# A change to a kernel

A Trainium2 kernel in raw Bass. Each change is traced through the code before it is run; then its result is given, and at the end why.

## The inputs

From the reference program:

~~~python
D_MODEL = 1024
BATCH = 1
SEQ = 1024
DEPTH = 2
GRID_W = 64
CTX_LEN = 256
HEAD_DIM = 64
BLOCK = 128
EPS = 1e-6
ROPE_BASE = 10000.0
DIFF_HEADS = 4
DIFF_V = 2 * HEAD_DIM
SWA_Q_HEADS = 8
SWA_KV_HEADS = 2
SWA_GROUP = SWA_Q_HEADS // SWA_KV_HEADS
WINDOW = 128
MLA_HEADS = 8
MLA_Q_LORA = 512
MLA_KV_LORA = 256
MLA_NOPE = 64
MLA_ROPE = 32
MLA_QK = MLA_NOPE + MLA_ROPE
MLA_V = 64
NA_HEADS = 8
NA_ROWS_MAX = 8
NA_COLS = 16
D_FF = 4 * D_MODEL
N_EVEN = (DEPTH + 1) // 2
N_ODD = DEPTH // 2
EVEN_SPLITS = (DIFF_HEADS * 2 * HEAD_DIM, DIFF_HEADS * 2 * HEAD_DIM, DIFF_HEADS * DIFF_V,
               SWA_Q_HEADS * HEAD_DIM, SWA_KV_HEADS * HEAD_DIM, SWA_KV_HEADS * HEAD_DIM)
ODD_SPLITS = (MLA_Q_LORA, MLA_KV_LORA, MLA_ROPE,
              NA_HEADS * HEAD_DIM, NA_HEADS * HEAD_DIM, NA_HEADS * HEAD_DIM)
EVEN_IN = sum(EVEN_SPLITS)
ODD_IN = sum(ODD_SPLITS)
MIX_OUT = DIFF_HEADS * DIFF_V + SWA_Q_HEADS * HEAD_DIM
kernel_name = 'hybrid_diffusion_prefix_trunk'
~~~

The reference program's inputs, by name, type and shape:

~~~text
x: float32 [1, 1024, 1024]
c: float32 [1, 1024]
ctx: float32 [1, 256, 1024]
c_ctx: float32 [1024]
ada_w: float32 [2, 1024, 6144]
ada_b: float32 [2, 6144]
norm1_g: float32 [2, 1024]
norm2_g: float32 [2, 1024]
w_out: float32 [2, 1024, 1024]
mlp_w1: float32 [2, 1024, 4096]
mlp_w2: float32 [2, 4096, 1024]
ev_w_in: float32 [1, 1024, 2304]
diff_q_g: float32 [1, 64]
diff_k_g: float32 [1, 64]
diff_lam: float32 [1, 4, 64]
diff_subln_g: float32 [1, 128]
swa_q_g: float32 [1, 64]
swa_k_g: float32 [1, 64]
swa_sink: float32 [1, 8]
od_w_in: float32 [1, 1024, 2336]
mla_qa_g: float32 [1, 512]
mla_kva_g: float32 [1, 256]
mla_wq_up: float32 [1, 512, 768]
mla_wkv_up: float32 [1, 256, 1024]
mla_q_g: float32 [1, 96]
mla_k_g: float32 [1, 96]
na_q_g: float32 [1, 64]
na_k_g: float32 [1, 64]
na_rpb: float32 [1, 8, 15, 31]
~~~

## The kernel

This version passes the check below. Parts that the changes do not touch are left out, as marked.

~~~python
from collections import namedtuple
from contextlib import ExitStack, contextmanager
import math
import numpy as np
import concourse.bass as bass
from concourse import mybir
ALU = mybir.AluOpType
ACT = mybir.ActivationFunctionType
AX = mybir.AxisListType
F32 = mybir.dt.float32
F32R = mybir.dt.float32r
P = 128
D_MODEL = 1024
KT = D_MODEL // P
SEQ = 1024
CTX = 256
TOK = SEQ + CTX
NT = TOK // P
LT = SEQ // P
GRID_W = 64
HD = 64
EPS = 1e-6
MASKED = -2.0 ** 100
DIFF_HEADS = 4
# ... lines 25 to 29 left out
NA_HEADS, NA_COLS, NA_ROWS = 8, 16, 8
RPB_R, RPB_C = 2 * NA_ROWS - 1, 2 * NA_COLS - 1
# ... lines 32 to 47 stand in the diff
    out = {}
    def rope(rot):
# ... lines 50 to 60 left out
        return np.ascontiguousarray(both.reshape(2, NT, P, rot).transpose(2, 0, 1, 3))
# ... lines 62 to 65 left out
    before, after = np.where(c >= q, 0, MASKED), np.where(c <= q, 0, MASKED)
    out["wmask"] = np.stack([before, after], 1).astype(np.float32)
    out["wband"] = np.stack([after.T, np.zeros((P, P)), before.T], 1).astype(np.float32)
# ... lines 69 to 72 left out
    out["cmaskT"] = np.tile(col.T, (2, 2))
# ... lines 74 to 77 left out
    out["rmask"] = np.ascontiguousarray(np.stack([first, last, first.T, last.T], 1))
    return out
# ... lines 80 to 85 stand in the diff
        self.rstd = sb("rstd", [P, TOK])
        self.mods = sb("mods", [P, 2, 6, KT, 2])
# ... lines 88 to 92 left out
        self.ps = st.enter_context(nc.psum_tensor("ps", [P, 8, 512], F32))
# ... lines 94 to 103 left out
        self.hT = [dram(f"hT{i}", [NT, P, 2, KT, P]) for i in range(2)]
        self.mix = [dram(f"mix{i}", [TOK, D_MODEL]) for i in range(2)]
        self.bias = dram("rpb_bias", [GRID_W, NA_HEADS * RPB_R, GRID_W])
        self.biasT = dram("rpb_biasT", [GRID_W, RPB_R + 1, NA_HEADS, GRID_W])
def opening(k):
# ... lines 109 to 115 stand in the diff
        HF = HALF // P
        N_HALVES = 2 * 6 * D_MODEL // HALF
# ... lines 118 to 133 left out
        TB, CB, AB = 0, 4, 6
        xin_sem, aw_sem = (s.xin0, s.xin1, s.xin2, s.xin3), (s.aw0, s.aw1, s.aw2)
        steps = [("x", t) for t in range(XB)]
        for n in range(N_HALVES):
            steps += [("ada", n)] + [("x", t) for t in (XB + 2 * n, XB + 2 * n + 1) if t < NT]
# ... lines 139 to 144 stand in the diff
                sp.dma_start(rows[16:32, :], i["norm1_g"].rearrange("l (k p) -> (l k) p", p=P)).then_inc(s.rows, 16)
                sp.dma_start(rows[32:48, :], i["norm2_g"].rearrange("l (k p) -> (l k) p", p=P)).then_inc(s.rows, 16)
                sp.dma_start(brows[:], i["ada_b"].rearrange("l (k p) -> (l k) p", p=P)).then_inc(s.rows, 16)
                for what, n in steps:
                    if what == "x":
                        if n >= XB:
                            sp.wait_ge(s.xTd, n - XB + 1)
                        sp.dma_start(xin[:, n % XB], x_rows[n] if n < LT else ctx_rows[n - LT]).then_inc(xin_sem[n % XB], 16)
                    else:
                        if n >= WB:
                            sp.wait_ge(s.wlo, n - WB + 1)
                        c = (n % 2) * HALF
                        sp.dma_start(aw[:, n % WB], ada_w[n // 12, n // 2 % 6, :, :, c:c + HALF]).then_inc(aw_sem[n % WB], 16)
# ... lines 158 to 200 left out
            def _(act):
                act.wait_ge(s.cols, 2)
                nc.scalar.activation(tmp[:], cols[:, 0:16], ACT.Exp, scale=-1.0).then_inc(s.neg, 1)
                def rows_out(n):
                    act.wait_ge(s.ada, n + 1)
                    if n >= 2:
                        act.wait_ge(s.colT, n - 1)
                    nc.scalar.copy(mrow[:, n % 2], k.ps[0:4, AB + n % 2, :]).then_inc(s.rowcp, 1)
                for what, n in steps:
                    if what == "x":
                        act.wait_ge(s.xTd, n + 1)
                        nc.scalar.copy(k.xT[:, 0:4, n * P:(n + 1) * P],
                                       k.ps[:, TB + 2 * (n % 2), :].rearrange("p (f q) -> p f q", q=P)).then_inc(s.xcpA, 1)
                    else:
                        act.wait_ge(aw_sem[n % WB], 16 * (n // WB + 1))
                        if n >= 2:
                            act.wait_ge(s.ada, n - 1)
                        nc.scalar.copy(awh[:, n % 2], aw[:, n % WB]).then_inc(s.whi, 1)
                        if n:
                            rows_out(n - 1)
                rows_out(N_HALVES - 1)
            @block.vector
            def _(dve):
# ... lines 224 to 273 left out
                modulation(N_HALVES - 2)
# ... lines 275 to 285 stand in the diff
                    if f >= 2:
                        act.wait_ge(s.acc, f - 1)
                    nc.scalar.activation(sq[:, f % 2, 0:n_tok], k.xT[:, f, 0:n_tok], ACT.Square).then_inc(s.sq, 1)
                act.wait_ge(s.sum, 1)
                for c, (c0, n) in enumerate(chunks):
                    nc.scalar.activation(k.rstd[:, c0:c0 + n], k.ps[:, c, 0:n], ACT.Sqrt, bias=k.eps[:],
                                         scale=1.0 / D_MODEL).then_inc(s.root, 1)
            @block.vector
            def _(dve):
                for f in range(KT):
                    dve.wait_ge(s.sq, f + 1)
                    if f == 0:
                        nc.vector.tensor_copy(acc[:, 0:n_tok], sq[:, 0, 0:n_tok]).then_inc(s.acc, 1)
                    else:
                        dve.wait_ge(s.acc, f)
                        nc.vector.tensor_tensor(acc[:, 0:n_tok], acc[:, 0:n_tok], sq[:, f % 2, 0:n_tok],
                                                ALU.add).then_inc(s.acc, 1)
                for c, (c0, n) in enumerate(chunks):
                    dve.wait_ge(s.root, c + 1)
                    nc.vector.reciprocal(k.rstd[:, c0:c0 + n], k.rstd[:, c0:c0 + n])
            @block.tensor
            def _(pe):
                pe.wait_ge(s.acc, KT)
                for c, (c0, n) in enumerate(chunks):
                    mm = pe.matmul(k.ps[:, c, 0:n], k.ones[:], acc[:, c0:c0 + n], start=True, stop=True)
                mm.then_inc(s.sum, 1)
def wait_then_store(sp, sem, value, begun):
    sp.wait_ge(sem, value)
    sp.sem_inc(begun, 1)
class Unit:
    def __init__(self, c0, width, heads=0, gain=None, gain_scale=1.0, rope=False, dst=None, base=0, v=0, v_dst=None,
                 latents=False):
        self.c0, self.width, self.heads, self.gain, self.gain_scale = c0, width, heads, gain, gain_scale
        self.rope, self.dst, self.base, self.v, self.v_dst, self.latents = rope, dst, base, v, v_dst, latents
def project(k, name, layer, w_in, col0, n_cols, units, keeps_h):
    nc = k.nc
    U = len(units)
    jobs = [(t, j) for t in range(NT) for j in range(U) if t < LT or not units[j].latents]
    N = len(jobs)
    first_of = [min(n for n in range(N) if jobs[n][0] == t) for t in range(NT)]
    last_of = [max(n for n in range(N) if jobs[n][0] == t) for t in range(NT)]
# ... lines 327 to 333 left out
    RAW, LAG, MB, TB = 6, 2, 4, 4
    v_width = max(u.v for u in units)
    def turned_after(n):
        return [n - LAG] if n - LAG in nth_head else []
# ... lines 338 to 344 stand in the diff
        raw = sb("wraw", [P, RAW, 512])
        h = sb("hfull", [P, KT, P]) if keeps_h else None
        hb = sb("hb", [P, 2, 2, KT, P], F32R)
        sq, y = sb("sqh", [P, 512]), sb("yh", [P, 2, 512])
# ... lines 349 to 354 left out
        rope = sb("rope", [P, 2, NT, HD]) if ropes else None
        turns = {j: sb(f"turns{j}", [P, 2, NT, HD]) for j in hu if ropes}
# ... lines 357 to 359 left out
        hs, hl, qd, vd = (s.hs0, s.hs1), (s.hl0, s.hl1), (s.qd0, s.qd1), (s.vd0, s.vd1)
        def h_tile(t):
            return f32(hb[:, t % 2].rearrange("p a f q -> p (a f q)"))
# ... lines 363 to 368 stand in the diff
                    sp.dma_start(h_tile(t), h_dram[t]).then_inc(hl[t % 2], 16)
                def store_h(t):
                    sp.wait_ge(s.h, t + 1)
                    sp.dma_start(h_dram[t], h_tile(t)).then_inc(hs[t % 2], 16)
                def store_heads(n):
                    t, u, x = jobs[n][0], units[jobs[n][1]], nth_head[n]
                    sp.wait_ge(s.tc, x + 1)
                    dst = u.dst[u.base:u.base + u.heads].rearrange("h r q -> r h q")
# ... lines 377 to 381 left out
                if not keeps_h:
# ... lines 383 to 406 left out
                for p in range(2):
# ... lines 408 to 410 left out
                    if keeps_h:
                        sp.wait_ge(hs[p], 16 * NT // 2)
            @block.tensor
            def _(pe):
                def products(n):
# ... lines 416 to 429 left out
                    for f in range(KT):
# ... lines 431 to 433 left out
                        pe.matmul(o, hb[:, t % 2, 0, f], wl[:, f, c], start=False, stop=False)
                        mm = pe.matmul(o, hb[:, t % 2, 1, f], wh[:, f, c], start=False, stop=(f == KT - 1))
# ... lines 436 to 449 left out
                for m in rest:
# ... lines 451 to 468 stand in the diff
                        act.wait_ge(wr[x % RAW], 16 * (x // RAW + 1))
                        nc.scalar.copy(wh[:, f, u.c0:u.c0 + u.width], raw[:, x % RAW, 0:u.width]).then_inc(s.whi, 1)
                def squares(n):
# ... lines 472 to 475 left out
                    nc.scalar.activation(sq[:, 0:u.heads * HD], k.ps[:, n % MB, 0:u.heads * HD], ACT.Square).then_inc(s.sq, 1)
                    act.wait_ge(s.red, x + 1)
                    nc.scalar.activation(rs[:, 0:u.heads], rs[:, 0:u.heads], ACT.Sqrt, bias=k.eps[:],
                                         scale=1.0 / HD).then_inc(s.root, 1)
                def high_part(n):
# ... lines 481 to 484 left out
                    nc.scalar.copy(qh[:, x % 2, 0:H, 0], y[:, x % 2, 0:H * HD].rearrange("p (h d) -> p h d", d=HD)).then_inc(s.hi, 1)
                def values(n):
# ... lines 487 to 490 left out
                    nc.scalar.copy(vst[:, x % 2, 0:u.v], k.ps[:, n % MB, u.heads * HD:u.heads * HD + u.v]).then_inc(s.vc, 1)
                def stage_heads(n):
                    u, x = units[jobs[n][1]], nth_head[n]
                    act.wait_ge(s.tr, x + 1)
                    if x >= 2:
                        act.wait_ge(qd[x % 2], 16 * (x // 2))
# ... lines 497 to 517 stand in the diff
            def _(dve):
                def split_h(t):
                    dve.wait_ge(s.ht, t + 1)
                    nc.vector.tensor_tensor(hb[:, t % 2, 1], h[:], f32(hb[:, t % 2, 0]), ALU.subtract).then_inc(s.h, 1)
# ... lines 522 to 532 left out
                def heads(n, before):
# ... lines 534 to 538 left out
                    dve.wait_ge(s.sq, me)
                    nc.vector.tensor_reduce(rs[:, 0:H], v3(sq), AX.X, ALU.add).then_inc(s.red, 1)
                    if before is not None:
                        low_part(before)
                    dve.wait_ge(s.root, me)
# ... lines 544 to 562 left out
                if keeps_h:
                    split_h(0)
                cut(0)
                before = None
                for n, (t, j) in enumerate(jobs):
                    if t == 0 and j + 1 < U:
                        cut(j + 1)
                    if n == 0:
                        if ropes:
                            dve.wait_ge(s.tab, 3 * len(hu))
                        else:
                            dve.wait_ge(s.gains, 16 * len(hu))
                            scaled = 0
                            for g in hu:
                                if units[g].gain_scale != 1.0:
# ... lines 578 to 591 stand in the diff
            def _(pool):
                def base(t):
# ... lines 594 to 596 left out
                    nc.gpsimd.tensor_tensor(h[:], k.xT[:, :, q], k.rstd[:, q].unsqueeze(1).broadcast_to([P, KT, P]),
                                            ALU.mult).then_inc(s.base, 1)
                def turning_tables(j, scaled):
# ... lines 600 to 603 left out
                    nc.gpsimd.tensor_tensor(turns[j][:, 0], rope[:, 0], gain[j][:].unsqueeze(1).broadcast_to([P, NT, HD]),
# ... lines 605 to 622 left out
class Rank:
    def __init__(self, col0, rank, extra, rank_gain, w_up, heads_gain, gain_scale, base, values):
        self.rank, self.extra, self.col0, self.rank_gain, self.w_up = rank, extra, col0, rank_gain, w_up
        self.heads_gain, self.gain_scale, self.base, self.values = heads_gain, gain_scale, base, values
        self.width, self.up = rank + extra, w_up.shape[1]
def project_low_rank(k, name, layer, w_in, q, kv):
    nc = k.nc
    H, D, R = MLA_HEADS, MLA_QK, MLA_ROPE
    ranks = (q, kv)
    jobs = [(t, r) for t in range(NT) for r in (0, 1) if r or t < LT]
    N = len(jobs)
    last_of = [max(n for n in range(N) if jobs[n][0] == t) for t in range(NT)]
    first_of = [min(n for n in range(N) if jobs[n][0] == t) for t in range(NT)]
# ... lines 636 to 641 left out
    nth_slice = {x: n for n, x in enumerate(slices)}
    RAW, LAG = 3, 2
# ... lines 644 to 650 stand in the diff
        wl = [sb(f"wl{r}", [P, KT, x.width], F32R) for r, x in enumerate(ranks)]
        uh = [sb(f"uh{r}", [P, RT[r], x.up], F32R) for r, x in enumerate(ranks)]
        ul = [sb(f"ul{r}", [P, RT[r], x.up], F32R) for r, x in enumerate(ranks)]
        raw = sb("raw", [P, RAW, 1024])
        hb = sb("hb", [P, 2, 2, KT, P], F32R)
# ... lines 656 to 661 left out
        sq, y = sb("sqh", [P, H, D]), sb("yh", [P, H, D])
# ... lines 663 to 669 left out
        rope = k.rstd[:, 0:2 * NT * R].rearrange("p (c t r) -> p c t r", c=2, t=NT)
# ... lines 671 to 676 left out
            return n * 4 + b + 1
# ... lines 678 to 683 stand in the diff
                    sp.dma_start(f32(hb[:, t % 2].rearrange("p a f q -> p (a f q)")), h_dram[t]).then_inc(hl[t % 2], 16)
# ... lines 685 to 690 left out
                def store(n):
                    t, r = jobs[n]
                    for b in range(4):
                        sp.wait_ge(s.tc, batch(n, b))
                        dst = k.qkC[ranks[r].base + 2 * b:ranks[r].base + 2 * b + 2].rearrange("h a r q -> r (h a) q")
# ... lines 696 to 719 left out
                for sem in qd:
                    sp.wait_ge(sem, 16 * N)
                sp.wait_ge(s.vd, 16 * len(value_jobs))
            @block.tensor
            def _(pe):
# ... lines 725 to 765 left out
                def turn_heads(n, batches):
                    if batches[0] == 0:
                        pe.wait_ge(s.lo, n + 1)
                    for b in batches:
                        if n or b >= 2:
                            pe.wait_ge(s.tc, batch(n, b - 2))
                        for x in range(4):
                            mm = pe.matmul(k.ps[0:D, TB + b % 2, x * P:(x + 1) * P], qh[:, n % 2, 2 * b + x // 2, x % 2], k.identr[:],
                                           start=True, stop=True)
                        mm.then_inc(s.tr, 1)
                products(0)
                for n in range(N + LAG):
                    if n < N:
                        turn_low(n)
                    if n >= LAG:
# ... lines 781 to 790 stand in the diff
                    r, f, up = slices[x]
                    act.wait_ge(wr[x % RAW], 16 * (x // RAW + 1))
                    dst = uh[r][:, f] if up else wh[r][:, f]
                    nc.scalar.copy(dst, raw[:, x % RAW, 0:ranks[r].up if up else ranks[r].width]).then_inc(s.whi, 1)
                def low_rank(n):
                    x = ranks[jobs[n][1]]
                    act.wait_ge(s.mm, n + 1)
                    if x.values:
# ... lines 799 to 803 left out
                        nc.scalar.copy(kr[:, v % 2], own).then_inc(s.kr, 1)
# ... lines 805 to 814 left out
                def stage_low(n):
# ... lines 816 to 819 left out
                    nc.scalar.copy(lowT[:, :, 0:rt], k.ps[:, LB:LB + 2].rearrange("p a (f q) -> p a f q", q=P)[:, :, 0:rt]).then_inc(s.atc, 1)
                def heads(n):
# ... lines 822 to 824 left out
                    if ranks[jobs[n][1]].values:
                        v = nth_value[n]
                        up3 = ups.rearrange("p (h d) -> p h d", d=MLA_NOPE + MLA_V)
                        nc.scalar.activation(sq[:, :, 0:MLA_NOPE], up3[:, :, 0:MLA_NOPE], ACT.Square).then_inc(s.sqd, 1)
                        if v:
                            act.wait_ge(s.vd, 16 * v)
                        nc.scalar.copy(vst[:].rearrange("p (h d) -> p h d", d=MLA_V), up3[:, :, MLA_NOPE:]).then_inc(s.vc, 1)
                    else:
                        nc.scalar.activation(sq[:], ups[:, 0:H * D].rearrange("p (h d) -> p h d", d=D), ACT.Square).then_inc(s.sqd, 1)
                def roots(n):
# ... lines 835 to 840 left out
                    nc.scalar.activation(rs[:], rs[:], ACT.Sqrt, bias=bias, scale=1.0 / D).then_inc(s.root, 1)
                def high_part(n):
# ... lines 843 to 846 left out
                    nc.scalar.copy(qh[:, n % 2, :, 0], y[:]).then_inc(s.hi, 1)
                def stage_heads(n, batches):
                    for b in batches:
                        act.wait_ge(s.tr, batch(n, b))
                        if n:
                            act.wait_ge(qd[b], 16 * n)
                        nc.scalar.copy(stage[:, b], k.ps[0:D, TB + b % 2].rearrange("p (x q) -> p x q", q=P)).then_inc(s.tc, 1)
# ... lines 854 to 858 left out
                for n in range(N + LAG):
# ... lines 860 to 864 left out
                    if n >= LAG:
                        stage_heads(n - LAG, (0, 1))
                    if 0 < n <= N:
# ... lines 868 to 878 stand in the diff
                    r, f, up = slices[x]
# ... lines 880 to 900 left out
                def heads(n):
# ... lines 902 to 907 left out
                    nc.vector.tensor_reduce(rs[:], sq[:, :, 0:w], AX.X, ALU.add).then_inc(s.red, 1)
                    dve.wait_ge(s.root, me)
# ... lines 910 to 952 left out
            def _(pool):
                pool.wait_ge(s.ropec, 16)
                pool.wait_ge(s.gains, 64)
                v4 = lambda ap: ap.rearrange("p (a b d) -> p a b d", a=2, b=2)
                for n in value_jobs:
                    t, v = jobs[n][0], nth_value[n]
                    a, u, done = kturn[:, 0], kturn[:, 1], kturn[:, 2]
                    pool.wait_ge(s.kr, v + 1)
                    if v:
                        pool.wait_ge(s.rk, v)
                    nc.gpsimd.tensor_tensor(a, kr[:, v % 2], gain[1][:, MLA_NOPE:D], ALU.mult).then_inc(s.ka, 1)
                    pool.wait_ge(s.ka, v + 1)
                    for b in range(2):
                        nc.gpsimd.tensor_tensor(v4(u)[:, :, b], v4(a)[:, :, 1 - b], v4(rope[:, 1, t])[:, :, b], ALU.mult).then_inc(s.ku, 1)
                    pool.wait_ge(s.ku, 2 * v + 2)
                    nc.gpsimd.tensor_tensor(a, a, rope[:, 0, t], ALU.mult).then_inc(s.kc, 1)
                    pool.wait_ge(s.kc, v + 1)
                    if v:
                        pool.wait_ge(s.kx, v)
                    nc.gpsimd.tensor_tensor(done, a, u, ALU.add).then_inc(s.rk, 1)
class BiasSpread:
    NAMES = "zero rows rowsR wide wideR turned bias"
    HR = NA_HEADS * RPB_R
    def __init__(self, k, rpb):
        self.k, self.rpb = k, rpb
    def tiles(self, sb):
# ... lines 979 to 1007 left out
class Piece:
    def __init__(self, q, runs, masks=(), bias=None):
        self.q, self.masks, self.bias = q, masks, bias
        self.tiles, self.mm, col = [], [], 0
        for key, n in runs:
            for c in range(0, n, P):
                self.tiles.append(((key + c) // P, min(P, n - c)))
            while n:
                m = min(n, 512 - col % 512)
                if self.mm and self.mm[-1][0] + self.mm[-1][2] == col and self.mm[-1][1] + self.mm[-1][2] == key and col % 512:
                    self.mm[-1] = (self.mm[-1][0], self.mm[-1][1], self.mm[-1][2] + m)
                else:
                    self.mm.append((col, key, m))
                col, key, n = col + m, key + m, n - m
        self.width = col
# ... lines 1023 to 1044 left out
class Step:
    def __init__(self, block, key, q, n, first, last):
        self.block, self.key, self.q, self.n, self.first, self.last = block, key, q, n, first, last
def steps_of_head(pieces):
    seen = [[t for t, _ in u.tiles] for u in pieces]
    out, blocks = [], []
    for b, q0 in enumerate(range(0, len(pieces), 4)):
        tiles = range(q0, min(q0 + 4, len(pieces)))
# ... lines 1053 to 1059 left out
def attend(k, name, pieces, heads, load_head, parts, v_width, mix, mix_col, sink=None, bias=None, beside=None):
# ... lines 1061 to 1072 left out
    OB, TB = 6, 7
# ... lines 1074 to 1085 left out
    def after(later):
        return [b for b in range(BLOCKS) if last_step[b] + later >= V]
# ... lines 1088 to 1094 stand in the diff
        q_sb = sb("q", [rows, 2, 2 if parts == "three" else 1, TOK], F32R)
        k_sb = sb("k", [rows, 2, 2, TOK], F32R)
        v_sb = sb("v", [P, 2, NT, v_width + 1])
        pt_sb = sb("pt", [P, PT, BANK])
        diag = sb("diag", [P, BLOCKS, 4, P], F32R)
        negmax = sb("nm", [P, BLOCKS, 4], F32R if sink is not None else F32)
# ... lines 1101 to 1103 left out
        if sink is not None:
# ... lines 1105 to 1107 left out
        if bias is not None:
# ... lines 1109 to 1127 left out
        def rough_added(p, u):
            out = [(c, P, wmask[:, m]) for m, c in u.masks]
            if u.bias:
                e0, n, edge = u.bias
                flat = b_sb[:, p].rearrange("p e c -> p (e c)")
                c, end = CTX, CTX + n * GRID_W
# ... lines 1134 to 1138 left out
                if edge:
                    out += [(CTX, P, rmask[:, 0]), (end - P, P, rmask[:, 1])]
            return out
        def added(p, t):
            out = []
            if t.key < LT and sink is not None:
                e = t.q - t.key + 1
                out.append((t.q, t.n, wband[:, e:e + t.n].rearrange("p e q -> p (e q)")))
            if t.key < LT and bias is not None:
# ... lines 1148 to 1152 left out
                        out.append((q, 1, rmask[:, 2 if t.key < q else 3]))
            return out
# ... lines 1155 to 1160 stand in the diff
                    sp.dma_start(sinks[:], sink.unsqueeze(0).broadcast_to([P, heads])).then_inc(s.tab, 16)
                if bias is not None:
# ... lines 1163 to 1165 left out
                def fetch(i, p, free):
                    if bias is not None:
# ... lines 1168 to 1173 left out
                def pair(i, first, last):
# ... lines 1175 to 1179 left out
                    for p in range(2):
# ... lines 1181 to 1184 left out
                        sp.dma_start(dst, o_sb[:, p]).then_inc(s.st0 if p == 0 else s.st1, 16)
# ... lines 1186 to 1190 left out
                sp.wait_ge(s.st0, 16 * PAIRS)
                sp.wait_ge(s.st1, 16 * PAIRS)
            @block.tensor
            def _(pe):
                if tables:
                    pe.wait_ge(s.rt, 1 if sink is None else 2)
# ... lines 1197 to 1297 left out
            def _(dve):
# ... lines 1299 to 1342 left out
                def result(i, b, first):
# ... lines 1344 to 1355 left out
                    if not first and b % NB == 0:
                        dve.wait_ge(s.st0 if p == 0 else s.st1, i * 16)
# ... lines 1358 to 1375 left out
            def _(pool):
                if beside is not None:
                    beside.on_gpsimd(s, pool)
def stacked_loader(qk, q_base, k_index, v_dram, v_index, v_width, n_q):
    def load(sp, i, p, places, _, sem):
# ... lines 1381 to 1385 left out
        sp.dma_start(f32(q_sb[:, 0, 0:n_q]), one(h + q_base)[:, 0:n_q]).then_inc(sem, 16)
        for part in range(2):
            for half in range(2):
                sp.dma_start(f32(k_sb[half * HD:(half + 1) * HD, part]), one(kh)[part * HD:(part + 1) * HD]).then_inc(sem, 16)
        sp.dma_start(v_sb, v_dram.rearrange("(t p) d -> p t d", p=P)[:, :, bass.ds(vh * v_width, v_width)]).then_inc(sem, 16)
    return load
def parts_loader(k):
    def load(sp, i, p, places, _, sem):
# ... lines 1394 to 1398 left out
        sp.dma_start(f32(q_sb[:, :, 0:SEQ]), one(h)[:, :, 0:SEQ]).then_inc(sem, 16)
        sp.dma_start(f32(k_sb), one(h + MLA_HEADS)).then_inc(sem, 16)
        sp.dma_start(v_sb, k.vC.rearrange("(t p) d -> p t d", p=P)[:, :, bass.ds(h * MLA_V, MLA_V)]).then_inc(sem, 16)
    return load
def bias_loader(k):
    def load(sp, i, p, place, placeT, sem):
        first_row = (i * 2 + p) * RPB_R + 1
        for q in range(2):
            sp.dma_start(place[q * GRID_W:(q + 1) * GRID_W],
                         k.bias[:, bass.ds(first_row - q, 2 * NA_ROWS - 2)]).then_inc(sem, 16)
            for key in range(2):
                first = 1 + q - key
                rows = k.biasT[:, first:first + 2 * NA_ROWS - 2].rearrange("k (d two) h c -> k d two h c", two=2)[:, :, 0]
                sp.dma_start(placeT[key * GRID_W:(key + 1) * GRID_W, :, q * GRID_W:(q + 1) * GRID_W],
                             rows[:, :, bass.ds(i * 2 + p, 1)].squeeze(2)).then_inc(sem, 16)
    return load
def attend_diff(k, name, ins):
    nc = k.nc
# ... lines 1417 to 1423 stand in the diff
        k_sb = sb("k", [P, 2, 2, 2, TOK], F32R)
        v_sb = sb("v", [P, 2, NT, DV])
        e_sb = sb("e", [P, 3, 2, TOK])
        pt_sb = sb("pt", [P, 2, NT, P])
# ... lines 1428 to 1432 left out
        TB, OB = 6, 7
# ... lines 1434 to 1439 left out
        def turns(v):
            return -(-len(pieces[v % NQ].tiles) // 4)
        def turn_nth(i, v, c):
            return i * sum(turns(x) for x in range(V)) + sum(turns(x) for x in range(v)) + c + 1
        N = PAIRS * V
# ... lines 1445 to 1447 left out
            return (i * V + v) % 3
# ... lines 1449 to 1454 stand in the diff
                    hd = i * 2 + p
                    for m in range(2):
                        sp.dma_start(f32(q_sb[:, p, m]), k.qkA[hd * 2 + m]).then_inc(sem, 16)
                        for part in range(2):
                            for half in range(2):
                                sp.dma_start(f32(k_sb[half * HD:(half + 1) * HD, p, m, part]),
                                             k.qkA[8 + hd * 2 + m, part * HD:(part + 1) * HD]).then_inc(sem, 16)
                    sp.dma_start(v_sb[:, p], k.vA.rearrange("(t p) d -> p t d", p=P)[:, :, hd * DV:(hd + 1) * DV]).then_inc(sem, 16)
                fetch(0, 0)
                fetch(0, 1)
                for i in range(PAIRS):
                    for p in range(2):
# ... lines 1467 to 1470 left out
                        sp.dma_start(dst, o_sb[:, p]).then_inc(s.st0 if p == 0 else s.st1, 16)
                sp.wait_ge(s.st0, 16 * PAIRS)
                sp.wait_ge(s.st1, 16 * PAIRS)
            @block.tensor
            def _(pe):
# ... lines 1476 to 1487 left out
                def turn(i, v, c):
# ... lines 1489 to 1495 left out
                    mm.then_inc(s.T, 1)
# ... lines 1497 to 1523 left out
            def _(act):
                act.wait_ge(s.lr, 1)
                nc.scalar.activation(lsum[:], lsum[:], ACT.Exp).then_inc(s.le, 1)
                def exps(i, v, m):
                    i, v = i + v // V, v % V
                    act.wait_ge(s.mx, map_nth(i, v, m))
                    if m == 0 and (i or v >= 3):
                        j, x = unit(i * V + v - 3)
                        act.wait_ge(s.T, turn_nth(j, x, turns(x) - 1))
# ... lines 1533 to 1535 left out
                def evacuate(i, v, c):
                    act.wait_ge(s.T, turn_nth(i, v, c))
# ... lines 1538 to 1556 left out
            def _(dve):
# ... lines 1558 to 1581 left out
                def result(i, v):
# ... lines 1583 to 1586 left out
                    if i and v % NQ == 0:
                        dve.wait_ge(s.st0 if p == 0 else s.st1, i * 16)
# ... lines 1589 to 1604 left out
def out_project(k, name, layer, n_tok, w_out, subln=None):
    nc = k.nc
    nt = n_tok // P
# ... lines 1608 to 1614 stand in the diff
        rows = sb("rows", [P, RB, D_MODEL])
        oh, ol = sb("oh", [P, KT, n_tok], F32R), sb("ol", [P, KT, n_tok], F32R)
        raw = sb("raw", [P, 2, KT, P])
        wh, wl = sb("wh", [P, 2, KT, P], F32R), sb("wl", [P, 2, KT, P], F32R)
        if subln is not None:
            sq, rs, gain = sb("sq", [P, 512]), sb("rs", [P, 2, DIFF_HEADS]), sb("gain", [P, P])
        rows_in = (s.in0, s.in1, s.in2, s.in3)
        w_dram = w_out.rearrange("(f p) (n c) -> n p f c", p=P, c=P)
# ... lines 1623 to 1628 stand in the diff
                    if t >= RB:
                        sp.wait_ge(s.T, t - RB + 1)
                    sp.dma_start(rows[:, t % RB], k.mix[layer][t * P:(t + 1) * P]).then_inc(rows_in[t % RB], 16)
                def pair(i, first, last):
                    for p in range(2):
                        if not first:
                            wait_then_store(sp, s.wlo, i * 2 + p - 1, s.g2)
                        sp.dma_start(raw[:, p], w_dram[bass.ds(i * 2 + p, 1)].squeeze(0)).then_inc(s.wr0 if p == 0 else s.wr1, 16)
                walk(sp, KT // 2, pair)
            @block.tensor
            def _(pe):
                for t in range(nt):
                    if subln is None:
# ... lines 1642 to 1649 left out
                    mm.then_inc(s.T, 1)
# ... lines 1651 to 1665 left out
            def _(act):
                def roots(t):
# ... lines 1668 to 1670 left out
                    nc.scalar.activation(sq[:], rows[:, t % RB, 0:512], ACT.Square).then_inc(s.sqa, 1)
                    act.wait_ge(s.red, t + 1)
                    nc.scalar.activation(rs[:, t % 2], rs[:, t % 2], ACT.Sqrt, bias=k.eps[:], scale=1.0 / P).then_inc(s.root, 1)
                if subln is not None:
                    roots(0)
                for t in range(nt):
                    if subln is not None and t + 1 < nt:
                        roots(t + 1)
                    act.wait_ge(s.T, t + 1)
                    nc.scalar.copy(oh[:, :, t * P:(t + 1) * P],
                                   k.ps[:, 2 * (t % 3):2 * (t % 3) + 2].rearrange("p b (f q) -> p (b f) q", q=P)).then_inc(s.hi, 1)
                def pair(i, first, last):
                    for p in range(2):
# ... lines 1684 to 1686 left out
                        nc.scalar.copy(wh[:, p], raw[:, p]).then_inc(s.whi, 1)
                walk(act, KT // 2, pair)
            @block.vector
            def _(dve):
# ... lines 1691 to 1694 left out
                def norm(t):
# ... lines 1696 to 1698 left out
                    nc.vector.tensor_reduce(rs[:, t % 2], heads(sq[:]), AX.X, ALU.add).then_inc(s.red, 1)
                    dve.wait_ge(s.root, t + 1)
# ... lines 1701 to 1741 left out
def mlp(k, name, layer, n_tok, w1, w2):
    nc = k.nc
    chunks = token_chunks(n_tok)
# ... lines 1745 to 1751 stand in the diff
        gh, gl = sb("gh", [P, F, n_tok], F32R), sb("gl", [P, F, n_tok], F32R)
# ... lines 1753 to 1763 left out
            return e - 2 if (e >= F + 2 or 2 <= e < F) else e - U + (F - 2 if e < F else KT - 2)
# ... lines 1765 to 1770 stand in the diff
                            wait_then_store(sp, s.wlo, nth(c, e - 2), s.tick)
                        src = w1_dram[bass.ds(c, 1), e].squeeze(0) if e < F else w2_dram[bass.ds(c, 1), e - F].squeeze(0)
                        sp.dma_start(raw[:, e % 2, 0:places(e)[2]], src).then_inc(s.wr0 if e % 2 == 0 else s.wr1, 16)
                walk(sp, C, chunk)
# ... lines 1775 to 1802 left out
            def _(act):
                def cut(c, e, first):
# ... lines 1805 to 1808 left out
                    nc.scalar.copy(wh[:, e % 2], raw[:, e % 2, 0:nf]).then_inc(s.whi, 1)
# ... lines 1810 to 1830 left out
            def _(dve):
# ... lines 1832 to 1843 left out
                def chunk(c, first, last):
                    for e in range(U):
# ... lines 1846 to 1849 left out
                        if e < F:
                            me = c * F + e + 1
                            dve.wait_ge(s.relu, me)
                            nc.vector.tensor_tensor(g[:], g[:], g[:], ALU.mult).then_inc(s.sq, 1)
                            dve.wait_ge(s.sq, me)
# ... lines 1855 to 1862 left out
            def _(pool):
                for f in range(KT):
                    for c, (c0, n) in enumerate(chunks):
                        if f:
                            pool.wait_ge(s.h, (f - 1) * SB + c + 1)
                        nc.gpsimd.tensor_tensor(g[:, c0:c0 + n], k.xT[:, f, c0:c0 + n], k.rstd[:, c0:c0 + n],
# ... lines 1869 to 1875 stand in the diff
            @block.tensor
            def _(pe):
                for t in range(LT):
                    if t >= 2:
                        pe.wait_ge(s.cp0, t - 1)
                        pe.wait_ge(s.cp1, t - 1)
                    for f in range(KT):
                        mm = pe.transpose(k.ps[:, 2 * (t % 2) + f // 4, (f % 4) * P:(f % 4 + 1) * P],
                                          k.xT[:, f, t * P:(t + 1) * P], k.ident[:])
                    mm.then_inc(s.T, 1)
            @block.scalar
            def _(act):
                for t in range(LT):
                    act.wait_ge(s.T, t + 1)
                    if t >= 2:
                        act.wait_ge(s.st0 if t % 2 == 0 else s.st1, 16 * (t // 2))
                    nc.scalar.copy(rows[:, t % 2, 0:512], k.ps[:, 2 * (t % 2)]).then_inc(s.cp0, 1)
            @block.vector
            def _(dve):
                for t in range(LT):
                    dve.wait_ge(s.T, t + 1)
                    if t >= 2:
                        dve.wait_ge(s.st0 if t % 2 == 0 else s.st1, 16 * (t // 2))
# ... lines 1899 to 1904 stand in the diff
                    sp.dma_start(out[t], rows[:, t % 2]).then_inc(s.st0 if t % 2 == 0 else s.st1, 16)
                sp.wait_ge(s.st0, 16 * LT // 2)
                sp.wait_ge(s.st1, 16 * LT // 2)
def trunk(nc, out, **ins):
    with ExitStack() as st:
        k = Core(nc, st, ins, out)
# ... lines 1911 to 1913 left out
        project(k, "pa", 0, ev, 0, 1024, [
            Unit(0, 512, 8, ins["diff_q_g"][0], HD ** -0.5, True, k.qkA, 0),
            Unit(512, 512, 8, ins["diff_k_g"][0], 1.0, True, k.qkA, 8)], keeps_h=True)
        project(k, "pb", 0, ev, 1024, 1280, [
            Unit(512, 512, 8, ins["swa_q_g"][0], HD ** -0.5, True, k.qkB, 0),
            Unit(1024, 256, 2, ins["swa_k_g"][0], 1.0, True, k.qkB, 8, v=128, v_dst=k.vB),
            Unit(0, 512, v=512, v_dst=k.vA)], keeps_h=False)
# ... lines 1921 to 1929 left out
        project(k, "pd", 1, od, MLA_QL + MLA_KVL + MLA_ROPE, 1536, [
            Unit(0, 512, 8, ins["na_q_g"][0], HD ** -0.5, False, k.qkD, 0, latents=True),
            Unit(512, 512, 8, ins["na_k_g"][0], 1.0, False, k.qkD, 8),
            Unit(1024, 512, v=512, v_dst=k.vD)], keeps_h=True)
# ... lines 1934 to 1941 left out
        out_project(k, "o1", 1, SEQ, ins["w_out"][1])
# ... lines 1943 to 1948 stand in the diff
    import concourse.bacc as _bacc
# ... lines 1950 to 1961 left out
~~~

## The check

Each version is built for the chip and then run in the instruction-level simulator with its race detector on. The run must end, and the outputs must be finite and agree with the reference within bounds. A version can fail by a data race, a semaphore race, a deadlock, NaN or inf, wrong values, a read of memory that it has not written, or a refusal by the build. The simulator fills memory that was never written with NaN and refuses most reads of bytes that still belong to an earlier tile.

## Change 1, to the kernel above

~~~diff
--- before.py
+++ after.py
@@ -32,16 +32,27 @@
 PADW = 2 * GRID_W - 1
 def f32(ap):
     return ap.bitcast(F32)
-@contextmanager
-def phase(nc, name, sems):
-    with ExitStack() as st:
-        s = namedtuple("Semaphores", sems)(*[st.enter_context(nc.semaphore(f"{name}_{n}")) for n in sems.split()])
+class Phases:
+    def __init__(self, nc):
+        self.nc, self.before = nc, None
+    @contextmanager
+    def phase(self, name, sems):
+        st = ExitStack()
+        s = namedtuple("Semaphores", sems)(*[st.enter_context(self.nc.semaphore(f"{name}_{n}")) for n in sems.split()])
         yield s
-        with nc.Block() as block:
+        if self.before is not None:
+            self.before[0].close()
+        self.before = (st, s)
+    def clear_before(self, sp):
+        if self.before is not None:
+            for sem in self.before[1]:
+                sp.sem_clear(sem)
+    def end(self):
+        with self.nc.Block() as block:
             @block.sync
             def _(sp):
-                for sem in s:
-                    sp.sem_clear(sem)
+                self.clear_before(sp)
+        self.before[0].close()
 def token_chunks(n):
     return [(c, min(512, n - c)) for c in range(0, n, 512)]
 def shape_constants():
@@ -80,6 +91,7 @@
 class Core:
     def __init__(self, nc, st, ins, out):
         self.nc, self.ins, self.out = nc, ins, out
+        self.phases = Phases(nc)
         def sb(name, shape, dt=F32):
             return st.enter_context(nc.sbuf_tensor(name, shape, dt))
         self.xT = sb("xT", [P, KT, TOK])
@@ -109,7 +121,7 @@
     nc, i = k.nc, k.ins
     names = ("consts rows rowsT cols ones neg e1 inv silu sh sl xin0 xin1 xin2 xin3 xTd xcpA xcpD "
              "aw0 aw1 aw2 whi wlo ada rowcp colT m1 modd m0")
-    with phase(nc, "open", names) as s, ExitStack() as st:
+    with k.phases.phase("open", names) as s, ExitStack() as st:
         def sb(name, shape, dt=F32):
             return st.enter_context(nc.sbuf_tensor(name, shape, dt))
         HALF = D_MODEL // 2
@@ -139,6 +151,7 @@
         with nc.Block() as block:
             @block.sync
             def _(sp):
+                k.phases.clear_before(sp)
                 sp.dma_start(k.ident[:], i["ident"]).then_inc(s.consts, 16)
                 sp.dma_start(rows[0:8, :], i["c"].rearrange("b (k p) -> (b k) p", p=P)).then_inc(s.rows, 16)
                 sp.dma_start(rows[8:16, :], i["c_ctx"].rearrange("(k p) -> k p", p=P)).then_inc(s.rows, 16)
@@ -275,11 +288,14 @@
                 modulation(N_HALVES - 1)
 def norm_stats(k, name, n_tok):
     nc = k.nc
-    with phase(nc, name, "sq acc sum root") as s, ExitStack() as st:
+    with k.phases.phase(name, "sq acc sum root") as s, ExitStack() as st:
         sq = st.enter_context(nc.sbuf_tensor(f"{name}_sq", [P, 2, TOK], F32))
         acc = st.enter_context(nc.sbuf_tensor(f"{name}_acc", [P, TOK], F32))
         chunks = token_chunks(n_tok)
         with nc.Block() as block:
+            @block.sync
+            def _(sp):
+                k.phases.clear_before(sp)
             @block.scalar
             def _(act):
                 for f in range(KT):
@@ -338,7 +354,7 @@
     rest = [n for n in head_jobs if n + LAG >= N]
     names = ("gains scaled ropec base fmod ht h hs0 hs1 hl0 hl1 wr0 wr1 wr2 wr3 wr4 wr5 whi wlo mm sq red y root ri u w yf hi lo "
              "tr tc qd0 qd1 vc vd0 vd1 tab")
-    with phase(nc, name, names) as s, ExitStack() as st:
+    with k.phases.phase(name, names) as s, ExitStack() as st:
         def sb(nm, shape, dt=F32):
             return st.enter_context(nc.sbuf_tensor(f"{name}_{nm}", shape, dt))
         wh, wl = sb("wh", [P, KT, n_cols], F32R), sb("wl", [P, KT, n_cols], F32R)
@@ -363,6 +379,7 @@
         with nc.Block() as block:
             @block.sync
             def _(sp):
+                k.phases.clear_before(sp)
                 def fetch_h(t):
                     if t >= 2:
                         sp.wait_ge(s.mm, last_of[t - 2] + 1)
@@ -451,18 +468,20 @@
                     turn(m)
             @block.scalar
             def _(act):
-                def modulate(t):
-                    act.wait_ge(s.base, t + 1)
+                def modulate(t, tiles):
+                    if tiles[0] == 0:
+                        act.wait_ge(s.base, t + 1)
                     w = 0 if t < LT else 1
-                    for f in range(KT):
+                    for f in tiles:
                         a = nc.scalar.activation(h[:, f], h[:, f], ACT.Identity, scale=k.mods[:, layer, 1, f, w:w + 1],
                                                  bias=k.mods[:, layer, 0, f, w:w + 1])
-                    a.then_inc(s.fmod, 1)
-                    act.wait_ge(s.fmod, t + 1)
-                    if t >= 2:
-                        act.wait_ge(s.mm, last_of[t - 2] + 1)
-                        act.wait_ge(hs[t % 2], 16 * (t // 2))
-                    nc.scalar.copy(hb[:, t % 2, 0], h[:]).then_inc(s.ht, 1)
+                    if tiles[-1] == KT - 1:
+                        a.then_inc(s.fmod, 1)
+                        act.wait_ge(s.fmod, t + 1)
+                        if t >= 2:
+                            act.wait_ge(s.mm, last_of[t - 2] + 1)
+                            act.wait_ge(hs[t % 2], 16 * (t // 2))
+                        nc.scalar.copy(hb[:, t % 2, 0], h[:]).then_inc(s.ht, 1)
                 def cut(j):
                     for f in range(KT):
                         x, u = j * KT + f, units[j]
@@ -497,21 +516,25 @@
                     nc.scalar.copy(stage[:, x % 2, 0:u.heads],
                                    k.ps[:, TB + 2 * (x % 2):TB + 2 * (x % 2) + 2].rearrange("p b (g q) -> p (b g) q", q=P)[:, 0:u.heads]).then_inc(s.tc, 1)
                 if keeps_h:
-                    modulate(0)
+                    modulate(0, range(KT))
                 cut(0)
+                if keeps_h:
+                    modulate(1, range(KT // 2))
                 for n, (t, j) in enumerate(jobs):
                     if t == 0 and j + 1 < U:
                         cut(j + 1)
-                    if keeps_h and n == first_of[t] and t + 1 < NT:
-                        modulate(t + 1)
                     if units[j].v:
                         values(n)
                     if units[j].heads:
                         squares(n)
+                    if keeps_h and n == first_of[t] and t + 1 < NT:
+                        modulate(t + 1, range(KT // 2, KT))
                     for m in turned_after(n):
                         stage_heads(m)
                     if units[j].heads:
                         high_part(n)
+                    if keeps_h and n == last_of[t] and t + 2 < NT:
+                        modulate(t + 2, range(KT // 2))
                 for m in rest:
                     stage_heads(m)
             @block.vector
@@ -578,14 +601,14 @@
                                     nc.vector.tensor_scalar(gain[g][:], gain[g][:], units[g].gain_scale, None, ALU.mult).then_inc(s.scaled, 1)
                                     scaled += 1
                             dve.wait_ge(s.scaled, scaled)
-                    if keeps_h and n == first_of[t] and t + 1 < NT:
-                        split_h(t + 1)
                     if units[j].heads:
                         heads(n, before)
                         before = n
                     elif before is not None:
                         low_part(before)
                         before = None
+                    if keeps_h and n == first_of[t] and t + 1 < NT:
+                        split_h(t + 1)
                 if before is not None:
                     low_part(before)
             @block.gpsimd
@@ -644,7 +667,7 @@
     IB, LB, UB, TB = (0, 7), 1, 3, 5
     names = ("gains scaled ropec hl0 hl1 wr0 wr1 wr2 whi wlo mm sql rl rli low ah alo at atc up kr kq kb ka ku kc rk kx vc "
              "sqd red y root ri yn w u yf hi lo tr tc qd0 qd1 qd2 qd3 vd")
-    with phase(nc, name, names) as s, ExitStack() as st:
+    with k.phases.phase(name, names) as s, ExitStack() as st:
         def sb(nm, shape, dt=F32):
             return st.enter_context(nc.sbuf_tensor(f"{name}_{nm}", shape, dt))
         wh = [sb(f"wh{r}", [P, KT, x.width], F32R) for r, x in enumerate(ranks)]
@@ -678,6 +701,7 @@
         with nc.Block() as block:
             @block.sync
             def _(sp):
+                k.phases.clear_before(sp)
                 def fetch_h(t):
                     if t >= 2:
                         sp.wait_ge(s.mm, last_of[t - 2] + 1)
@@ -781,10 +805,10 @@
                         turn_heads(n - LAG, (0, 1))
                     if n + 1 < N:
                         products(n + 1)
+                    if n >= LAG:
+                        turn_heads(n - LAG, (2, 3))
                     if n < N:
                         up_products(n)
-                    if n >= LAG:
-                        turn_heads(n - LAG, (2, 3))
             @block.scalar
             def _(act):
                 def cut(x):
@@ -868,11 +892,11 @@
                         high_part(n - 1)
                     if n + 1 < N:
                         low_rank(n + 1)
+                    if n >= LAG:
+                        stage_heads(n - LAG, (2, 3))
                     if n < N:
                         heads(n)
                         roots(n)
-                    if n >= LAG:
-                        stage_heads(n - LAG, (2, 3))
             @block.vector
             def _(dve):
                 def cut(x):
@@ -1088,7 +1112,7 @@
     names = "ld0 ld1 st0 st1 tab rt vone R top nm sm dg S ex pv ocp oT es ls ri o mk bl0 bl1 bh bp"
     if beside is not None:
         names += " " + beside.NAMES
-    with phase(nc, name, names) as s, ExitStack() as st:
+    with k.phases.phase(name, names) as s, ExitStack() as st:
         def sb(nm, shape, dt=F32):
             return st.enter_context(nc.sbuf_tensor(f"{name}_{nm}", shape, dt))
         rows = MLA_QK if parts == "three" else P
@@ -1155,6 +1179,7 @@
         with nc.Block() as block:
             @block.sync
             def _(sp):
+                k.phases.clear_before(sp)
                 if sink is not None:
                     sp.dma_start(mtab[:, 0:2], k.ins["wmask"]).then_inc(s.tab, 16)
                     sp.dma_start(mtab[:, 2:5], k.ins["wband"]).then_inc(s.tab, 16)
@@ -1417,7 +1442,7 @@
     pieces = [Piece(q, [(0, TOK)]) for q in range(LT)] + [Piece(q, [(SEQ, CTX)]) for q in range(LT, NT)]
     NQ, V, PAIRS, DV = NT, 2 * NT, DIFF_HEADS // 2, 2 * HD
     names = "ld0 ld1 lam lp lr le l1 nl S mx ex r1 c mix T ev pv r0 o st0 st1"
-    with phase(nc, name, names) as s, ExitStack() as st:
+    with k.phases.phase(name, names) as s, ExitStack() as st:
         def sb(nm, shape, dt=F32):
             return st.enter_context(nc.sbuf_tensor(f"{name}_{nm}", shape, dt))
         q_sb = sb("q", [P, 2, 2, TOK], F32R)
@@ -1449,6 +1474,7 @@
         with nc.Block() as block:
             @block.sync
             def _(sp):
+                k.phases.clear_before(sp)
                 sp.dma_start(lam4[:], ins["diff_lam"][0].unsqueeze(0).broadcast_to([P, 4, HD])).then_inc(s.lam, 16)
                 def fetch(i, p):
                     sem = s.ld0 if p == 0 else s.ld1
@@ -1608,7 +1634,7 @@
     chunks = token_chunks(n_tok)
     SB = len(chunks)
     names = "in0 in1 in2 in3 g sqa red root ri ya yb T hi lo wr0 wr1 whi wlo mm x g2"
-    with phase(nc, name, names) as s, ExitStack() as st:
+    with k.phases.phase(name, names) as s, ExitStack() as st:
         def sb(nm, shape, dt=F32):
             return st.enter_context(nc.sbuf_tensor(f"{name}_{nm}", shape, dt))
         RB = 4
@@ -1623,6 +1649,7 @@
         with nc.Block() as block:
             @block.sync
             def _(sp):
+                k.phases.clear_before(sp)
                 if subln is not None:
                     sp.dma_start(gain[:], subln.unsqueeze(0).broadcast_to([P, P])).then_inc(s.g, 16)
                 for t in range(nt):
@@ -1745,7 +1772,7 @@
     SB = len(chunks)
     C, F, U = FF // FFC, FFC // P, FFC // P + KT
     names = "f fm hh h wr0 wr1 whi wlo mm relu sq gh g x tick"
-    with phase(nc, name, names) as s, ExitStack() as st:
+    with k.phases.phase(name, names) as s, ExitStack() as st:
         def sb(nm, shape, dt=F32):
             return st.enter_context(nc.sbuf_tensor(f"{name}_{nm}", shape, dt))
         hh, hl = sb("hh", [P, KT, n_tok], F32R), sb("hl", [P, KT, n_tok], F32R)
@@ -1765,6 +1792,7 @@
         with nc.Block() as block:
             @block.sync
             def _(sp):
+                k.phases.clear_before(sp)
                 def chunk(c, first, last):
                     for e in range(U):
                         if not (first and e < 2):
@@ -1869,7 +1897,7 @@
                                                 ALU.mult).then_inc(s.f, 1)
 def closing(k):
     nc = k.nc
-    with phase(nc, "close", "T cp0 cp1 st0 st1") as s, ExitStack() as st:
+    with k.phases.phase("close", "T cp0 cp1 st0 st1") as s, ExitStack() as st:
         rows = st.enter_context(nc.sbuf_tensor("out_rows", [P, 2, D_MODEL], F32))
         out = k.out.rearrange("b (t p) d -> (b t) p d", p=P)
         with nc.Block() as block:
@@ -1899,6 +1927,7 @@
                     nc.vector.tensor_copy(rows[:, t % 2, 512:1024], k.ps[:, 2 * (t % 2) + 1]).then_inc(s.cp1, 1)
             @block.sync
             def _(sp):
+                k.phases.clear_before(sp)
                 for t in range(LT):
                     sp.wait_ge(s.cp0, t + 1)
                     sp.wait_ge(s.cp1, t + 1)
@@ -1943,6 +1972,7 @@
         norm_stats(k, "n3", SEQ)
         mlp(k, "m1", 1, SEQ, ins["mlp_w1"][1], ins["mlp_w2"][1])
         closing(k)
+        k.phases.end()
 _OUTS = [((1, SEQ, D_MODEL), "float32")]
 def kernel(**inputs):
     import numpy as _np
~~~

### Trace

1. The hunks in order.
- `phase` becomes class `Phases`. A phase keeps its semaphores past its end, and `clear_before` clears the previous phase's set.
- `Core` gains `self.phases`.
- `opening`, `norm_stats`, `project`, `project_low_rank`, `attend`, `attend_diff`, `out_project`, `mlp` and `closing` enter through `k.phases.phase`, and each sync program begins with `clear_before`. `norm_stats` gets a new sync program.
- `project`, scalar: `modulate(t, tiles)` is split into halves and its calls move. It touches `h`, `hb`, `base`, `fmod`, `ht`.
- `project`, vector: `split_h(t + 1)` moves behind `heads`.
- `project_low_rank`, tensor: `turn_heads(n - LAG, (2, 3))` moves before `up_products(n)`.
- `project_low_rank`, scalar: `stage_heads(n - LAG, (2, 3))` moves before `heads(n)`.
- `trunk` ends with `k.phases.end()`.

2. Lifetime of semaphores. Could phase N+1 receive numbers that are still dirty? Entering N+1 allocates while `self.before` still holds N. At the exit of N, the code after `yield s` runs `self.before[0].close()`, which frees N-1, then sets `self.before = (st, s)`. N-1 was cleared by N's sync program, so the freed numbers are zero once N's block has ended. For the first phase `before` is None, so `clear_before` in `opening` emits nothing and nothing is closed. At the last, `closing` clears the phase before it, its exit frees that set, and `end()` clears and frees closing's own. Every set is cleared exactly once.

3. Is each clear ordered with the old waits and increments? The old code cleared in a fresh Block after the phase's Block, and the numbers could be given to the next phase straight away. The clear now sits at the head of the next phase's Block, one Block boundary after the last use, as the old clear did. The clearing program's own phase uses a different set, because the two sets are held together, so no wait in that Block can meet the clear. Reuse comes one boundary after the clear, again as before. This rests on a Block boundary ordering all engines, which the old form needed in both places.

4. Count. `project` names about 40 semaphores and `project_low_rank` about 50. Two sets alive are near 90, and the Trainium skill's overview gives 256 per core. `attend` with `BiasSpread.NAMES` adds about 37 beside a neighbour of 50 or fewer. There is room. Sets are released in the order they were taken rather than in reverse. No printed line shows an allocator that objects.

5. Data across phases. One Block boundary now separates `norm_stats` from its reader instead of two. The last `nc.vector.reciprocal(k.rstd...)` has no semaphore, and the next phase reads `k.rstd` on gpsimd. The old second Block held only sync work. The ordering rests on the boundary of the vector engine's own Block, which is still there.

6. `modulate` by hand, NT = 10, KT = 8. Prologue: tile 0 whole, then `cut(0)`, then tile 1 features 0..3. At `first_of[0]`: tile 1 features 4..7, fmod reaches 2, and the copy gives ht = 2. At `last_of[0]`: tile 2 features 0..3. Middle, t = 4: `first_of[4]` finishes tile 5 and `last_of[4]` starts tile 6. Last: `last_of[7]` starts tile 9, `first_of[8]` finishes it, and tile 10 is stopped by `t + 2 < NT`. Every half comes once and in order, so fmod and ht reach 10.

7. Hazard on `h`, which has one slot. Does the second half lack its wait on `base`? The first half has `act.wait_ge(s.base, t + 1)` on the same queue, ahead of it. The increment sits on the feature 7 activation. The scalar queue is strict FIFO by the Trainium skill's PSUM page, and `act.wait_ge(s.fmod, t + 1)` precedes the copy. The interposed `squares` use `sq`, `rs` and PSUM, not `h`. Vector reads `h` after `ht`. When gpsimd may overwrite `h` is decided in left-out lines 594 to 596, which did not change; vector still raises `s.h` only after its read.

8. Hazard on `hb`. Before writing slot (t+1)%2, scalar waits `s.mm >= last_of[t-1] + 1` and the `hs` store count, for example 16 * 1 for tile 2. Vector's write of half 1 follows `ht`, so it inherits both.

9. Is there a cycle between scalar and vector in `project`? At n = `first_of[t]`, scalar runs `squares(n)`, which needs `red` from vector's `heads(n)`. Vector reaches `heads(n)` without waiting for `ht`, since `split_h` is now behind it. Within `heads`, `low_part(before)` needs `high_part(before)`, issued one job earlier on scalar. Then scalar runs `modulate(t + 1)` and raises `ht`; vector's `split_h(t + 1)` proceeds; `high_part(n)` needs `y` from `heads(n)`, which is already issued. With the old vector order, the new scalar order would have locked: `split_h` waiting on `ht`, and `squares` waiting on `red`. The two moves match.

10. At `last_of[t]`, scalar waits base t+3. That needs `h` freed by `split_h(t + 1)`, issued on vector at `first_of[t]`, an earlier job. In `pd`, tiles 8 and 9 have jobs j = 1, 2, so first and last still differ. The tensor engine's products for tile t+1 need `split_h(t + 1)`, which needs only `squares(first_of[t])` and earlier work.

11. The prologue's `modulate(1, range(KT // 2))` now stands before `cut(1)`. Could base 2 depend on `cut(1)`? Vector's `split_h(0)` precedes its own `cut(0)`, so `s.h` = 1 comes early. Gpsimd might build turning tables before `base(1)`, and those need the gains and rope DMAs. If sync issued those only after weight slices that wait on later cuts, `pa` would lock. The deciding lines, 383 to 406 and 605 to 622, are left out. Nothing printed shows such an order, so this stays a residual risk. `pd` has no rope tables.

12. Low rank, iteration n. Tensor: turns 0,1; products(n+1); turns 2,3; up_products(n). Scalar: stage 0,1; high_part(n-1); low_rank(n+1); stage 2,3; heads(n). Turn b = 2 waits `tc` of batch 0, staged before it on scalar. `low_rank(n+1)` needs `mm` n+2, issued before turns 2,3. Stage 2,3 needs `tr`, issued before `up_products`; `heads(n)` needs `up`, issued after. Neither engine waits for the other's later work.
For n = 2: turn (0,2) waits tc >= 1, (0,3) waits 2, and stage gives 3 and 4. At n = 3, turn (1,0) waits batch(1,-2) = 3, already met. At n = N+1 only turns and stages remain.
TB banks are 5 and 6, and up starts at 3 with at most 1024 columns, banks 3 and 4: disjoint. `stage_heads` also waits `qd[b] >= 16 * n` for the previous job's store, whose `tc` is older.

13. Weighing. No new operand, tensor or shape appears beyond feature slices of `h`. The riskiest new access is the scalar half-tile write of `h` one job early, closed by `act.wait_ge(s.base, t + 1)` behind vector's `s.h`. What remains is step 11's hidden order, where a deadlock would be the failure met first, and the allocator's tolerance for release out of order. The forecast is that the version passes.

Verdict before the run: it passes the check (chance of passing: 80 in 100).

### Result

The version passed the check. It also gave the right result on a Trainium2 chip.

## Why change 1 passed

A near version deadlocked:

~~~text
DeadlockException: Deadlock detected!
simulate(): machine quiescent with 62 timeline(s) still parked — deadlock:
  core 0 I-1364: parked on SemWait { wait: SyncWait { sync_type: semaphore, id: 139, ant_name: Some("pa_h"), wait_mode: sem_ge_imm, wait_value: Some(2), wait_reg: None }, receive_overhead_ns: 0 }
  core 0 I-1493: parked on SemWait { wait: SyncWait { sync_type: semaphore, id: 139, ant_name: Some("pa_h"), wait_mode: sem_ge_imm, wait_value: Some(2), wait_reg: None }, receive_overhead_ns: 29 }
~~~

From that version to this one:

~~~diff
--- before.py
+++ after.py
@@ -294,4 +294,7 @@
         chunks = token_chunks(n_tok)
         with nc.Block() as block:
+            @block.sync
+            def _(sp):
+                k.phases.clear_before(sp)
             @block.scalar
             def _(act):
@@ -599,6 +602,4 @@
                                     scaled += 1
                             dve.wait_ge(s.scaled, scaled)
-                    if keeps_h and n == first_of[t] and t + 1 < NT:
-                        split_h(t + 1)
                     if units[j].heads:
                         heads(n, before)
@@ -607,4 +608,6 @@
                         low_part(before)
                         before = None
+                    if keeps_h and n == first_of[t] and t + 1 < NT:
+                        split_h(t + 1)
                 if before is not None:
                     low_part(before)
~~~

The easiest break is the handshake between scalar and vector in `project`. Scalar now runs `squares(n)`, which waits `act.wait_ge(s.red, x + 1)`, before `modulate(t + 1, range(KT // 2, KT))`, whose last copy raises `s.ht`. Vector raises `red` in `heads(n, before)`. So `split_h(t + 1)`, which begins `dve.wait_ge(s.ht, t + 1)` with its own argument, must stand after `heads`. The change places it there.

The near version kept `split_h(t + 1)` ahead of `heads`. At n = 0 vector then waits for `ht` = 2, while scalar waits in `squares(0)` for `red` = 1, which vector has not reached. `s.h` stays at 1. The message agrees: both instructions it shows are parked on `pa_h` with wait value 2. `sp.wait_ge(s.h, t + 1)` in `store_h(1)` is one wait of that value; the waits on `s.h` of the tensor engine and gpsimd would stand in left-out lines. It does not name the scalar–vector pair, which comes from the code.

The near version also lacked `clear_before` in `norm_stats`, so the set of the phase before each `norm_stats` was freed uncleared. Semaphores left too high would not hold `pa_h` below 2; that lack alone is not run. The deciding rule is that each engine's queue meets its waits in issue order.

The trace in hindsight. The forecast was right. Step 9 decided it: it found the cycle that the old vector order would have made with the new scalar order, and the near run shows a deadlock in `pa`. Step 4 has a false count: "`attend` with `BiasSpread.NAMES` adds about 37". The printed names are 26 plus 7, so 33; two sets alive still stay well under 256. Step 11 rested on left-out lines for the order of the weight fetches and the turning tables; the pass settles that this order does not lock. Step 4's doubt about releasing sets in the order taken is settled too, since the version built and ran. Steps 3 and 5 rest on a Block boundary ordering all engines, which no printed line states; the passing checks on the simulator and the chip agree with it.

To carry over. When a producer's increment is moved behind another wait on one engine, check that the consumer engine issues the increment for that wait before it blocks on the moved one. Here `split_h` had to follow `heads` once the copy that raises `ht` followed `squares`.
